# A change to a kernel

A Trainium2 kernel in raw Bass. Each change is traced through the code before it is run; then its result is given, and at the end why.

## The inputs

From the reference program:

~~~python
D_MODEL = 1024
BATCH = 1
SEQ = 512
DEPTH = 1
MEM_LEN = 256
HD = 64
SB_HEADS = 8
FOX_HEADS = 8
MEM_HEADS = 4
MEM_HD = 128
D_SB = SB_HEADS * HD
D_FOX = FOX_HEADS * HD
D_MEM = MEM_HEADS * MEM_HD
N_BRANCH = 3
D_FF = 4 * D_MODEL
BLOCK_Q = 128
EPS = 1e-6
NEG_INF = -1e30
SPLITS = (D_SB, D_SB, D_SB, D_FOX, D_FOX, D_FOX, FOX_HEADS, D_MEM, N_BRANCH * D_MODEL)
D_IN = sum(SPLITS)
CHUNK = 64
A_HEADS = 8
A_DK = 128
A_DV = 128
A_QK = A_HEADS * A_DK
A_VW = A_HEADS * A_DV
CONV_K = 4
A_CONV_CH = 2 * A_QK + A_VW
B_HEADS = 16
B_DH = 64
B_W = B_HEADS * B_DH
BAND_CHUNKS = 8
BAND_LEN = (BAND_CHUNKS + 1) * CHUNK
MAX_REL = 256
N_REL = (CHUNK - 1) + MAX_REL + 1
M_HEADS = 4
M_DH = D_MODEL // M_HEADS
D_FF_2 = ((8 * D_MODEL + 3 * 256 - 1) // (3 * 256)) * 256
IN_SPLITS = (A_QK, A_QK, A_VW, A_VW, A_HEADS, A_HEADS, B_W, B_W, B_W, D_MODEL, D_MODEL)
N_IN = sum(IN_SPLITS)
_drawn_inputs = setup_inputs
def setup_inputs(seed=0):
    out = dict(first_inputs(seed))
    for name, value in second_inputs(seed + 1).items():
        if name != "x":
            out[name + "_2"] = value
    return out
def setup_inputs(seed=0):
    import zlib
    import numpy as np
    out = dict(_drawn_inputs(seed))
    spreads = {}
    factors = {'g_mix_norm': 5.003,
     'g_mem_norm': 8.0,
     'g_fox_q': 8.0,
     'g_fox_k': 8.0,
     'g_mem_q': 8.0,
     'g_mem_k': 8.0,
     'g_mlp_norm': 3.028,
     'norm_mix_2': 7.69,
     'head_norm_2': 8.0,
     'rel_bias_2': 3.099,
     'norm_xattn_2': 8.0,
     'norm_mem_2': 8.0,
     'norm_ffn_2': 19.347,
     'norm_final_2': 8.059}
    for name, (base, spread) in spreads.items():
        noise = np.random.default_rng([zlib.crc32(name.encode()), seed]).standard_normal(out[name].shape)
        drawn = base * np.exp(spread * noise) if base else spread * noise
        out[name] = __import__('jax').numpy.asarray(drawn.astype(out[name].dtype))
    for name, factor in factors.items():
        out[name] = (out[name] * factor).astype(out[name].dtype)
    return out
~~~

## The kernel

This version passes the check below. Parts that the changes do not touch are left out, as marked.

~~~python
from collections import Counter
from contextlib import ExitStack
from dataclasses import dataclass, field
import concourse.bass as bass
from concourse import mybir
F32 = mybir.dt.float32
F32R = mybir.dt.float32r
I32 = mybir.dt.int32
BF16 = mybir.dt.bfloat16
ACT = mybir.ActivationFunctionType
ALU = mybir.AluOpType
AX = mybir.AxisListType
T = 512
# ... lines 14 to 18 left out
UNIT = 8
NEG = -1e30
VECS = [("g_mix_norm", 8), ("g_mem_norm", 8), ("g_mlp_norm", 8), ("norm_mix_2", 8), ("norm_xattn_2", 8),
        ("norm_mem_2", 8), ("norm_ffn_2", 8), ("norm_final_2", 8), ("g_fox_q", 1), ("g_fox_k", 1),
        ("g_mem_q", 1), ("g_mem_k", 1), ("head_norm_2", 1), ("conv_w_2", 96),
        ("b_forget", 8), ("a_log_2", 8), ("dt_bias_2", 8)]
VOFF = {}
for _n, _w in VECS:
# ... lines 27 to 36 stand in the diff
    r, c = i[:, None], i[None, :]
    cf = np.zeros((128, NCF), np.float32)
    def put(name, a):
        cf[:, CF[name][0]:CF[name][0] + CF[name][1]] = a
    put("ident", r == c)
    put("ones", 1.0)
    put("nones", -1.0)
    put("pair", r // 64 == c // 64)
    put("ntri", np.where(r >= c, -1.0, 0.0))
    put("tri", r <= np.arange(896)[None, :] - 384)
    put("ctri", (r <= c) & (r // 64 == c // 64))
    put("cend", r // 64 == c // 64)
    lev = []
# ... lines 50 to 63 stand in the diff
    place: str
    freed: list
    bank: int = -1
    before: list = field(default_factory=list)
@dataclass(eq=False)
class Gemm:
    name: str
    col: int
# ... lines 72 to 89 left out
class Hand:
    def __init__(self, k, engine):
        self.k, self.engine, self.tail, self.waited = k, engine, None, {}
    def up(self, name, *keys, by=1):
        sem = SEM.get(name, name)
        n = self.k.count[sem] = self.k.count[sem] + by
        for key in keys:
            self.k.values[name, key] = n
        self.tail = name, n
        return self.k.sem(sem), by
# ... lines 100 to 105 left out
class Kernel:
    def __init__(self, nc, ctx, dram, values, tails):
        self.nc, self.ctx, self.dram, self.values, self.tails = nc, ctx, dram, values, tails
        self.count, self.sems, self.open = Counter(), {}, []
        self.first = not values
# ... lines 111 to 119 left out
    def at(self, name, key):
        return self.sem(name), 1 if self.first else self.values[name, key]
# ... lines 122 to 125 left out
    def cf(self, name, a=0, n=None):
        o, w = CF[name]
        return self.cft[:, o + a:o + a + (n or w)]
    def cb(self, name):
        o, w = CB[name]
        return self.cbt[:, o:o + w]
    def sb(self, name, shape, dt=F32):
        cm = self.nc.sbuf_tensor(name, shape, dt)
        self.open.append(cm)
        return cm.__enter__()
# ... lines 136 to 138 left out
    def allocate(self):
        sb, two = self.sb, range(2)
# ... lines 141 to 168 left out
    def allocate_block1(self):
        sb, two = self.sb, range(2)
# ... lines 171 to 196 left out
    def allocate_block2(self):
        sb, two = self.sb, range(2)
        self.ya = sb("ya", [128, 8, T])
        m1 = len(self.open)
        self.oa = sb("oah", [128, 8, T], F32R), sb("oal", [128, 8, T], F32R)
        self.cx = [sb(f"cx{i}", [128, T + 3]) for i in two]
# ... lines 203 to 218 stand in the diff
        self.bq, self.bk = [sb(f"bq{i}", [128, T]) for i in two], [sb(f"bk{i}", [128, T]) for i in two]
        self.bv, self.bvT = [sb(f"bv{i}", [128, 4, 128]) for i in two], sb("bvT", [128, T])
        self.band = [sb(f"band{i}", [128, T]) for i in range(4)]
        self.bd = {n: [sb(f"bd{n}{i}", [128, w]) for i in two] for n, w in (("p", T), ("pt", T), ("st", 4), ("zb", T))}
# ... lines 223 to 225 left out
    def allocate_xattn(self):
        sb, two = self.sb, range(2)
# ... lines 228 to 235 left out
def st(kind, what, *uses):
    return kind, what, uses
# ... lines 238 to 248 left out
def pipe(items):
    tail = None
    for g, n in items:
        yield from mix(*([g] if tail is None else [g, tail]))
        tail = n
# ... lines 254 to 295 left out
class Schedule:
# ... lines 297 to 299 left out
    def gemm(self, name, col, ks, src, ev, place, freed, n=T, extra=(), **a):
# ... lines 301 to 304 left out
    def proj(self, name, col, out, place, ph, scale=1.0):
        key = (name, col, 0)
# ... lines 307 to 341 left out
        for _ in range(3):
# ... lines 343 to 349 left out
        src = ("mem", w)
# ... lines 351 to 366 left out
    def residual(self, name, src, ks, ph=None, gain=None, free=None):
# ... lines 368 to 399 left out
        r, key = k.qr[s][:], ("w_in", col, 0)
# ... lines 401 to 467 left out
    def block1(self):
# ... lines 469 to 487 left out
        gcol = (3592, 4616, 5640)
# ... lines 489 to 510 left out
    def ff1(self):
        k = self.k
        yield [st("tables", None)]
        for c in range(4):
            for m in range(8):
                name, col, t = "w_ff_up", 1024 * c + 128 * m, 8 * c + m
# ... lines 517 to 522 left out
    def gdn_scalars(self):
# ... lines 524 to 529 left out
        ub, ub2 = Use("b7", [("gs_row", 0)]), Use("b6", [("gs_row", 1)])
        rows = [Use(f"gbc{h}", self.gbc_freed(h)) for h in range(2)]
# ... lines 532 to 579 left out
    def gdn_prep(self, h):
        u = {}
        U = lambda n, place, *freed: u.setdefault(n, Use(place, list(freed)))
# ... lines 583 to 585 left out
        side = [[st("gp_eg", (h, u), U("eg", "gRk", ("gp_egc", h), ("gp_qd", h))), self.decay(h, "incl", ("gp_pt", h))],
                [st("gp_qd", (h, u), U("egc", f"ceg{c}", *self.scan_freed(h)), U("qd", f"cqd{c}", *self.scan_freed(h)),
                    U("qk", "b2", ("gp_pt", h)), U("pt", f"cpt{c}", *self.scan_freed(h)))],
                [st("gp_rk", (h, u), U("ktr", "b2", ("gp_kd", h)), U("Rk", "gRk", ("pe_wt", h)), U("kd", f"ckd{c}", *self.scan_freed(h)))],
                [st("gp_rv", (h, u), U("vtr", "b2", ("gp_rv", h)), U("Rv", "gRv", ("pe_u", h)))]]
        if h < 6:
            r = Use(f"gbc{h % 2}", self.gbc_freed(h + 2))
            side[0].append(st("gdn_rows", (h + 2, r), r))
        yield [st("gp_kk", (h, u), u["kk"], u["LT"])]
        yield [st("gp_xy", (h, u), u["ltr"], u["X"], u["Y"])] + side[0]
        for n in range(1, 6):
            yield [st("gp_P", (h, n, u), U(("P", n), "b3", ("gp_P", (h, n))), U(("p1", n), "gP", ("pe_Y", (h, n))))] + (side[n] if n < 4 else [])
            yield [st("gp_Y", (h, n, u), *([U(("Xb", n), "b5", ("gp_X", (h, n)))] if n < 5 else []),
                      U(("Yb", n), "b4", ("gp_Y", (h, n))))]
        tail = [self.decay(h + 1, "chunk", ("gp_lt", h + 1))] if h < 7 else []
        yield tail + [st("gp_uw", (h, u), U("ub", "b3", ("gp_u", h)), U("wb", "b4", ("gp_wt", h)),
                         U("u", f"cu{c}", *self.scan_freed(h)), U("wt", f"cwt{c}", *self.scan_freed(h)))]
    def decay(self, h, mask, freed):
        u = Use("gD", [freed])
        return st("decay", (h, mask, u), u)
    def scan_freed(self, h):
        return [("pe_po", (h, 7)), ("gc_u", (h, 7)), ("gc_s", (h, 6))]
    def gdn_scan(self, h):
        k, c = self.k, h % 2
        u = {"b6": Use("b6", [("gc_o", h)]), "S": Use(f"cs{c}", [("pe_po", (h, 7))]), "oT": Use("goT", [("sp_hi", ("oa", h)), ("sp_lo", ("oa", h))])}
        for _ in range(3):
# ... lines 612 to 626 left out
    def block2(self):
        k = self.k
        yield [st("lo_engine", "pool"), st("gdn_start", None)]
        yield from self.proj("w_in_2", 4096, k.goT, Use("goT", [("pe_small", "gdn")]), "mix2")
        yield from par(self.gdn_scalars(), self.gdn_proj(0))
        pre = {}
        def pre_gates(i):
            bufs = [(f"g{n}{i}", k.g3[i][n]) for n in "qkv"] + ([("gz2", k.gz[2]), ("gz0", k.gz[0])] if i else [])
# ... lines 635 to 641 stand in the diff
            if h >= 1:
                g.append(self.gdn_scan(h - 1))
            if h < 8:
                g.append(self.gdn_prep(h))
# ... lines 646 to 731 left out
        for kind, what, uses in steps:
# ... lines 733 to 772 left out
def tensor_program(k, pe):
    hand = Hand(k, "pe")
    at, up, fresh = k.at, hand.up, hand.fresh
    bank = [b[:] for b in k.banks]
    blk = [slice(128 * j, 128 * j + 128) for j in range(4)]
    def mm(out, w, r, start, stop):
        return pe.matmul(out, w, r, start=start, stop=stop, skip_group_check=True)
    def tr(out, in_):
        return pe.transpose(out, in_, k.cf("ident"))
    def free(use):
        for ref in use.before:
            if fresh(*ref):
                pe.wait_ge(*at(*ref))
# ... lines 786 to 795 left out
        if g.src in ("osb", "ofx", "ob"):
# ... lines 797 to 826 left out
    def rms(ph, use):
# ... lines 828 to 831 left out
        mm(bank[7], k.cf("ones"), k.acc[:], True, True).then_inc(*up("pe_rms", ph))
    def mem_rms(w, use):
        pe.wait_ge(*at("acc_add", (w, 7)))
        free(use)
        mm(bank[7][:, 0:NM], k.cf("ones"), (k.nm1, k.nm2)[w - 1][1][:], True, True).then_inc(*up("pe_nrms", w))
    def head_norm(o):
        pe.wait_ge(*at("hn_sq", o.no))
        free(o.u_bank)
        mm(bank[o.u_bank.bank][:, 0:o.n], o.ones, o.sq, True, True).then_inc(*up("pe_hn", o.no))
# ... lines 841 to 849 left out
    def sb_scores(o):
        p, pb, s2 = o.i, 64 * o.hh, o.i % 2
        reg = sb_regions(o)
        wait(("dve_ev", ("w_in", 128 * p, 0)), ("dve_ev", ("w_in", 512 + 128 * p, 0)), ("cb", 0))
# ... lines 854 to 869 left out
    def sb_values(o):
        pb = 64 * o.hh
# ... lines 872 to 879 left out
    def soft_bufs(o):
# ... lines 881 to 884 left out
        PT = k.sbA[o.hh][:, T:2 * T] if fox else k.bd["pt"][o.hh][:]
        return q, kk, v, P, PT
    def soft_scores(o, b):
        q, kk, _, _, _ = soft_bufs(o)
        pb, n, z = 64 * o.hh, 128 * b + 128, bank[2 + o.hh]
# ... lines 890 to 905 left out
    def soft_values(o, b):
        _, _, v, _, PT = soft_bufs(o)
        pb = 64 * o.hh
# ... lines 909 to 954 left out
    def gdn_cols(use):
# ... lines 956 to 959 left out
        mm(bank[7][:, 32:64], k.cf("cend"), a, False, True).then_inc(*up("pe_gcol", 0))
    def gdn_row(use, use2):
        free(use)
        for j in range(4):
            i = mm(bank[7][0:8, blk[j]], k.al[:, j, :], k.cf("ctri"), j == 0, True)
        i.then_inc(*up("pe_grow", 0))
        free(use2)
        pe.wait_ge(*at("gs_bl", 0))
        for j in range(4):
# ... lines 969 to 993 stand in the diff
        free(u[n + "tr"])
        for c in blk:
            i = tr(bank[2][:, c], k.g3[h % 2][n][:, c])
        i.then_inc(*up("pe_%str" % n, h))
# ... lines 998 to 1023 stand in the diff
        free(u["w", n])
        mm(bank[7][rows, 0:128], C["wt"][:, col], C["s"][:], True, True).then_inc(*up("pe_cw", (h, n)))
        mm(bank[6][:, col], C["s"][:], C["qd"][:, col], False, False)
    def scan_s(h, n, u):
        C, rows, c, col, at_ = scan_places(h, n)
        if n == 0:
            free(u["b6"])
            wait(("gp_qd", h), ("gp_pt", h), ("gp_kd", h), ("gp_u", h), ("gp_wt", h))
        uu = C["uu"][rows, :] if n else C["u"][rows, c]
        if n:
            pe.wait_ge(*at("gc_u", (h, n)))
        if n < 7:
            free(u["s", n])
            mm(bank[7][:, 128:256], C["kd"][rows, c], uu, True, True).then_inc(*up("pe_cs", (h, n)))
        mm(bank[6][:, col], uu, C["pt"][rows, at_:at_ + 64], n == 0, True).then_inc(*up("pe_po", (h, n)))
# ... lines 1039 to 1056 left out
        for use in uses:
# ... lines 1058 to 1064 left out
    for kind, a in k.order:
# ... lines 1066 to 1131 left out
def scalar_program(k, act):
    hand = Hand(k, "act")
    at, up, fresh = k.at, hand.up, hand.fresh
    bank = [b[:] for b in k.banks]
    def free(use):
        for ref in use.before:
            if fresh(*ref):
                act.wait_ge(*at(*ref))
# ... lines 1140 to 1145 left out
    def split_hi(u):
# ... lines 1147 to 1149 left out
        act.activation(k.whi[u % NSPLIT][:], k.stage[u % NSTAGE][:], ACT.Copy).then_inc(*up("whi", u))
# ... lines 1151 to 1161 left out
    def next_h(ph, i, gain, src_ref, h_free, uses):
        src = k.x[:, i, :]
        act.wait_ge(*at(*src_ref))
        if gain:
            if h_free:
                wait(("pe_w", h_free))
            act.activation(k.hh[:, i, :], src, ACT.Copy, scale=k.vec(gain, i)).then_inc(*up("h_hi", (ph, i)))
# ... lines 1169 to 1175 left out
    def rsqrt(out, ssq, scale, name, key, done, done_key):
        act.activation(out, ssq, ACT.Ln, scale=scale, bias=k.eps[:, 0:1]).then_inc(*up(name, key))
        act.wait_ge(*at(name, key))
        act.activation(out, out, ACT.Exp, scale=-0.5).then_inc(*up(done, done_key))
# ... lines 1180 to 1191 left out
    def mem_hi(w, i):
        tmp, hi = (k.nm1, k.nm2)[w - 1][2][i % 2], (k.mh1, k.mh2)[w - 1][0]
        act.wait_ge(*at("nout", (w, i)))
        act.activation(hi[:, i, :], tmp[:], ACT.Copy).then_inc(*up("sp_hi", (("mem", w), i)))
# ... lines 1196 to 1203 left out
    def turn(o):
# ... lines 1205 to 1207 left out
        src = bank[o.u_bank.bank][:, 0:128 * o.nb].rearrange("p (b c) -> p b c", c=128)
        act.activation(o.out, src, ACT.Copy).then_inc(*up("act_turn", o.no))
    def evict(g, place):
        a, o = g.a, bank[g.use.bank][:, 0:g.n]
        if g.ev == "copy":
# ... lines 1213 to 1215 left out
            act.activation(a["out"], o, ACT.Copy).then_inc(*up("act_ev", g.key))
# ... lines 1217 to 1221 left out
        elif g.ev == "up":
# ... lines 1223 to 1225 left out
            act.activation(k.u1[0][:, a["t"] % 16, :], a["b"][:], ACT.Copy).then_inc(*up("sp_hi", ("u1", a["t"])))
# ... lines 1227 to 1230 left out
        elif g.ev == "times":
# ... lines 1232 to 1234 left out
            act.activation(k.u2[0][:, a["t"] % 16, :], a["s"][:], ACT.Copy).then_inc(*up("sp_hi", ("u2", a["t"])))
    def merge(tag, m, A, ref):
# ... lines 1237 to 1240 left out
        act.activation((k.mg1 if tag == "b1" else k.mg2)[0][:, m, :], A, ACT.Copy).then_inc(*up("sp_hi", (mg, m)))
    wide = [512, 512, 256]
    def sb_log(o):
        A = k.sbA[o.hh][:]
        act.wait_ge(*at("sb_abs", o.no))
        act.activation(A, A, ACT.Exp, scale=-1.0).then_inc(*up("sb_e", o.no))
        act.wait_ge(*at("sb_e", o.no))
        act.activation(A, A, ACT.Ln, bias=1.0).then_inc(*up("sb_ln", o.no))
    def sb_weights(o):
# ... lines 1250 to 1252 left out
        for b in range(3):
            act.activation(W[:, 512 * b:512 * b + wide[b]], bank[2 + 3 * o.hh + b][:, 0:wide[b]], ACT.Exp).then_inc(*up("act_w", (o.no, b)))
    def out_hi(o):
        pb = 64 * o.hh
# ... lines 1257 to 1262 left out
        act.activation(hi[pb:pb + 64, o.i, :], src[pb:pb + 64, :], ACT.Copy).then_inc(*up("o_hi", (o.src, o.i, o.hh)))
    def soft_exp(o, b):
# ... lines 1265 to 1268 left out
        act.activation(P[:, 0:n], zb[:, 0:n], ACT.Exp, scale=0.125 if fox else 1.0, bias=s[:, 1:2], accum_out=s[:, 2:3]).then_inc(*up("sm_p", (o.no, b)))
    def soft_turn(o, b):
        n = 128 * b + 128
        PT = k.sbA[o.hh][:, T:T + n] if o.kind == "fox" else k.bd["pt"][o.hh][:, 0:n]
        free(o.uses["pt", b])
        act.wait_ge(*at("pe_pt", (o.no, b)))
        act.activation(PT, bank[4 + o.hh][:, 0:n], ACT.Copy).then_inc(*up("sm_t", (o.no, b)))
# ... lines 1276 to 1282 left out
    def pair_turn(n, u):
        for j in range(2):
            free(u["pt", j])
            wait(("mp_tr", n))
            act.activation(k.sbA[j][:, 2 * T:], half[j], ACT.Copy).then_inc(*up("mp_t", n))
    def pair_out(n, u):
        c = slice(256 * (n % 2), 256 * (n % 2) + 256)
        act.wait_ge(*at("mp_o", n))
        act.activation(k.om[0][:, n // 2, c], bank[7][:, 0:256], ACT.Copy).then_inc(*up("m_hi", (n // 2, n % 2)))
# ... lines 1292 to 1297 left out
    def cross_turn(i, b, u, n):
# ... lines 1299 to 1301 left out
        act.activation(k.xa["pt"][w][:, 0:NM], bank[4 + w][:, 0:NM], ACT.Copy).then_inc(*up("xa_t", (i, b)))
    def cross_out(i):
        wait(("pe_xo", (i, 1)), ("pe_xo", (i, 3)))
        for j in range(2):
            act.activation(k.o3[0][:, 2 * i + j, :], bank[6 + j], ACT.Copy).then_inc(*up("o_hi", ("o3", 2 * i + j)))
    def softplus(x, e, tag):
        act.wait_ge(*at("sp_abs", tag))
        act.activation(e[:], e[:], ACT.Exp, scale=-1.0).then_inc(*up("sp_e", tag))
        act.wait_ge(*at("sp_e", tag))
        act.activation(e[:], e[:], ACT.Ln, bias=1.0).then_inc(*up("sp_ln", tag))
    def forget_row(use):
        act.wait_ge(*at("pe_frow", 0))
        act.activation(k.fr[0:8, :], bank[use.bank][0:8, :], ACT.Copy, scale=-8.0).then_inc(*up("ff_row", 0))
    def gdn_in():
        softplus(k.al, k.ale, "al")
        act.activation(k.ea[:], k.vrow("a_log_2"), ACT.Exp).then_inc(*up("gs_ea", 0))
        softplus(k.be, k.bee, "be")
    def gdn_cols():
        flat = lambda t: t[:].rearrange("p b h -> p (b h)")
        act.wait_ge(*at("gs_bl", 0))
        act.activation(k.bcol[:], k.be[:], ACT.Exp).then_inc(*up("gs_bcol", 0))
        act.wait_ge(*at("pe_gcol", 0))
        act.activation(flat(k.gcol), bank[7][:, 0:32], ACT.Copy).then_inc(*up("gs_g", 0))
        act.wait_ge(*at("gs_er", 0))
        act.activation(flat(k.ercol), flat(k.ercol), ACT.Exp).then_inc(*up("gs_ercol", 0))
        act.wait_ge(*at("gs_bg", 0))
        act.activation(flat(k.bgcol), flat(k.bgcol), ACT.Exp).then_inc(*up("gs_bgcol", 0))
    def gdn_rows():
        act.wait_ge(*at("pe_grow", 0))
        act.activation(k.ya[0:8, 0, :], bank[7][0:8, :], ACT.Copy).then_inc(*up("gs_row", 0))
        act.wait_ge(*at("pe_grow", 1))
        act.activation(k.ya[0:8, 1, :], bank[6][0:8, :], ACT.Copy).then_inc(*up("gs_row", 1))
    def decay(h, mask, u):
        act.wait_ge(*at("dc_mask", (h, mask)))
        act.activation(k.gD, k.gD, ACT.Exp).then_inc(*up("decay", (h, mask)))
    def sigmoids(items, uses):
        for e, (n, g, buf, ref) in enumerate(items):
            free(uses[e])
            wait(ref)
            act.activation(k.ce[e][:], buf[:], ACT.Sigmoid).then_inc(*up("sig", (n, g)))
# ... lines 1342 to 1348 stand in the diff
        act.wait_ge(*at("pe_u", h))
        act.activation(C["u"][:], bank[3], ACT.Copy).then_inc(*up("gp_u", h))
        free(u["wt"])
        act.wait_ge(*at("pe_wt", h))
        act.activation(C["wt"][:], bank[4], ACT.Copy).then_inc(*up("gp_wt", h))
    def scan_out(h, u):
        free(u["oT"])
        act.wait_ge(*at("pe_po", (h, 7)))
        act.activation(k.goT, bank[6], ACT.Copy).then_inc(*up("gc_o", h))
    def scan_hi(h):
        act.wait_ge(*at("gs_oz", h))
        act.activation(k.oa[0][:, h, :], k.goT, ACT.Copy).then_inc(*up("sp_hi", ("oa", h)))
    for kind, a in k.order:
# ... lines 1362 to 1439 left out
def vector_program(k, dve):
    hand = Hand(k, "dve")
    at, up, fresh = k.at, hand.up, hand.fresh
    bank = [b[:] for b in k.banks]
    r4 = lambda t: t.rearrange("p (b c) -> p b c", c=128)
    def free(use):
        for ref in use.before:
            if fresh(*ref):
                dve.wait_ge(*at(*ref))
# ... lines 1449 to 1452 left out
    def tt(out, a, b, op):
        return dve.tensor_tensor(out, a, b, op)
# ... lines 1455 to 1462 left out
    def split_lo(u):
        dve.wait_ge(*at("whi", u))
        tt(k.wlo[u % NSPLIT][:], k.stage[u % NSTAGE][:], k.whi[u % NSPLIT][:].bitcast(F32), ALU.subtract).then_inc(*up("wlo_dve", u))
# ... lines 1466 to 1468 left out
    def h_lo(ph, i, gain):
        dve.wait_ge(*at("h_hi", (ph, i)))
        stt(k.hl[:, i, :], k.x[:, i, :], k.vec(gain, i), k.hh[:, i, :].bitcast(F32), ALU.mult, ALU.subtract).then_inc(*up("h_lo", (ph, i)))
    def times_r(out, ps, scale):
        return stt(out, ps, scale, k.R[:], ALU.mult, ALU.mult)
    def evict(g):
# ... lines 1475 to 1483 left out
        elif g.ev == "branch":
# ... lines 1485 to 1488 left out
            tt(A if j == 0 else a["t"], o, a["s"], ALU.mult).then_inc(*up("dve_ev", g.key))
            if j:
                dve.wait_ge(*at("dve_ev", g.key))
                tt(A, A, a["t"], ALU.add).then_inc(*up("gt_add", (a["tag"], a["m"], j)))
        elif g.ev == "res":
            m = a["m"]
            dve.wait_ge(*at("pe_w", g.key))
            tt(k.x[:, m, :], o, k.x[:, m, :], ALU.add).then_inc(*up("dve_ev", g.key))
            if a["ph"] and a["gain"]:
                h_lo(a["ph"], m, a["gain"])
        elif g.ev == "up":
            free(g.uses[0])
            dve.wait_ge(*at("pe_w", g.key))
            stt(a["b"][:], o, 0.0, k.R[:], ALU.max, ALU.mult).then_inc(*up("dve_ev", g.key))
            dve.wait_ge(*at("dve_ev", g.key))
            tt(a["b"][:], a["b"][:], a["b"][:], ALU.mult).then_inc(*up("up_sq", a["t"]))
# ... lines 1505 to 1510 left out
        elif g.ev == "times":
# ... lines 1512 to 1515 left out
            tt(a["s"][:], a["g"][:], a["s"][:], ALU.mult).then_inc(*up("ff_prod", a["t"]))
    def merge(tag, m, A, ref):
        if tag == "a2":
            dve.wait_ge(*at(*ref))
            dve.tensor_copy(k.ya[:, m, :], A).then_inc(*up("gt_copy", m))
        elif tag == "b2":
            dve.wait_ge(*at(*ref))
            tt(A, A, k.ya[:, m, :], ALU.add).then_inc(*up("gt_ya", m))
    def mem_norm(w, i, gain):
# ... lines 1525 to 1530 left out
        stt(tmp[i % 2][:], x[:, i, :], k.vec(gain, i), r[:], ALU.mult, ALU.mult).then_inc(*up("nout", (w, i)))
    def head_norm(o):
# ... lines 1533 to 1535 left out
        stt(o.out, o.raw, o.gain, o.r, ALU.mult, ALU.mult).then_inc(*up("hn_out", o.no))
# ... lines 1537 to 1550 left out
    def sb_after(o, s):
        if 0 < s < 3:
# ... lines 1553 to 1555 left out
            tt(c, c, A[:, woff[s + 1]:woff[s + 1] + n - 128], ALU.add).then_inc(*up("sb_after", (o.no, s)))
    def out_lo(o):
        pb = 64 * o.hh
        src = bank[2 + 3 * o.hh] if o.kind == "sb" else bank[6]
        hi, lo = {"osb": k.osb, "ofx": k.ofx, "ob": k.ob}[o.src]
        dve.wait_ge(*at("o_hi", (o.src, o.i, o.hh)))
        tt(lo[pb:pb + 64, o.i, :], src[pb:pb + 64, :], hi[pb:pb + 64, o.i, :].bitcast(F32), ALU.subtract).then_inc(*up("o_lo", (o.src, o.i, o.hh)))
# ... lines 1563 to 1566 left out
    def soft_max(o, b):
# ... lines 1568 to 1577 left out
        dve.tensor_scalar(s[:, 1:2], s[:, 0:1], -0.125 if fox else -1.0, None, ALU.mult).then_inc(*up("sm_nm", (o.no, b)))
    def soft_scale(o, b):
# ... lines 1580 to 1584 left out
        dve.tensor_scalar(P[:, 0:n], P[:, 0:n], s[:, 3:4], None, ALU.mult).then_inc(*up("sm_n", (o.no, b)))
    def pair_max(n, u):
# ... lines 1587 to 1590 left out
        dve.tensor_scalar(k.mmst[:, 2:4], k.mmst[:, 0:2], -128 ** -0.5, None, ALU.mult).then_inc(*up("mp_nm", n))
    def pair_scale(n, u):
# ... lines 1593 to 1595 left out
        for j in range(2):
            P = k.sbW[j][:, 2 * T:]
            dve.tensor_scalar(P, P, k.mmst[:, 6 + j:7 + j], None, ALU.mult).then_inc(*up("mp_n", (n, j)))
    def pair_out(n, u):
        c = slice(256 * (n % 2), 256 * (n % 2) + 256)
        dve.wait_ge(*at("m_hi", (n // 2, n % 2)))
        tt(k.om[1][:, n // 2, c], bank[7][:, 0:256], k.om[0][:, n // 2, c].bitcast(F32), ALU.subtract).then_inc(*up("m_lo", (n // 2, n % 2)))
    def cross_max(i, b, u, n):
# ... lines 1604 to 1609 left out
        dve.tensor_scalar(s[:, 1:2], s[:, 0:1], -1 / 16, None, ALU.mult).then_inc(*up("xa_nm", (i, b)))
    def cross_scale(i, b, u, n):
# ... lines 1612 to 1616 left out
        dve.tensor_scalar(P, P, s[:, 3:4], None, ALU.mult).then_inc(*up("xa_n", (i, b)))
    def cross_out(i):
        for j in range(2):
            t = 2 * i + j
            dve.wait_ge(*at("o_hi", ("o3", t)))
            tt(k.o3[1][:, t, :], bank[6 + j], k.o3[0][:, t, :].bitcast(F32), ALU.subtract).then_inc(*up("o_lo", ("o3", t)))
# ... lines 1623 to 1628 left out
    def softplus_end(x, e, tag, name):
        dve.wait_ge(*at("sp_ln", tag))
        stt(x[:], x[:], 0.0, e[:], ALU.min, ALU.subtract).then_inc(*up(name, 0))
# ... lines 1632 to 1637 left out
    def gdn_in(use):
# ... lines 1639 to 1642 left out
        dve.tensor_scalar(k.al[:], k.al[:], -1.0, None, ALU.mult).then_inc(*up("gs_neg", 0))
# ... lines 1644 to 1648 left out
        tt(k.al[:], k.al[:], k.ea[:].unsqueeze(1).to_broadcast([128, 4, 8]), ALU.mult).then_inc(*up("gs_al", 0))
        softplus_abs(k.be, k.bee, "be")
        softplus_end(k.be, k.bee, "be", "gs_bl")
    def gdn_cols():
        flat = lambda t: t[:].rearrange("p b h -> p (b h)")
        dve.wait_ge(*at("gs_g", 0))
        tt(flat(k.ercol), bank[7][:, 32:64], flat(k.gcol), ALU.subtract).then_inc(*up("gs_er", 0))
        dve.wait_ge(*at("gs_bl", 0))
        tt(flat(k.bgcol), flat(k.gcol), flat(k.be), ALU.add).then_inc(*up("gs_bg", 0))
    def conv(n, h, part, use):
        j = "qkv".index(n)
        o, cx, c = k.g3[h % 2][n][:], k.cx[j % 2], 8 * j + h
        w = [k.vec("conv_w_2", 24 * x + c) for x in range(4)]
        if part == 0:
            free(use)
            wait(("dve_ev", ("w_in_2", 128 * c, 0)))
            dve.tensor_scalar(o, cx[:, 0:T], w[0], None, ALU.mult).then_inc(*up("conv", (n, h, 0)))
        for x in ((1,), (2, 3))[part]:
            dve.wait_ge(*at("conv", (n, h, x - 1)))
            stt(o, cx[:, x:x + T], w[x], o, ALU.mult, ALU.add).then_inc(*up("conv", (n, h, x), *([(n, h)] if x == 3 else [])))
# ... lines 1669 to 1691 stand in the diff
        dve.wait_ge(*at("gp_eg", h))
        dve.tensor_copy(C["eg"][:], k.gRk[:, 63:T:64]).then_inc(*up("gp_egc", h))
        free(u["qd"])
        wait(("hn_out", ("l2q", h)))
        tt(C["qd"][:], q[:], k.gRk, ALU.mult).then_inc(*up("gp_qd", h))
# ... lines 1697 to 1703 stand in the diff
        dve.wait_ge(*at("pe_ktr", h))
        tt(r4(k.gRk), r4(bank[2]), bc(k.bgcol, h), ALU.mult).then_inc(*up("gp_rk", h))
        free(u["kd"])
        tt(r4(k.gcell[h % 2]["kd"][:]), r4(bank[2]), bc(k.ercol, h), ALU.mult).then_inc(*up("gp_kd", h))
    def prep_rv(h, u):
        free(u["Rv"])
        dve.wait_ge(*at("pe_vtr", h))
        tt(r4(k.gRv), r4(bank[2]), bc(k.bcol, h), ALU.mult).then_inc(*up("gp_rv", h))
# ... lines 1712 to 1724 stand in the diff
        dve.wait_ge(*at("pe_cw", (h, n)))
        tt(C["uu"][rows, :], C["u"][rows, c], bank[7][rows, 0:128], ALU.subtract).then_inc(*up("gc_u", (h, n)))
    def scan_s(h, n, u):
        if n == 7:
            return
        C = k.gcell[h % 2]
# ... lines 1731 to 1739 left out
    def final():
        dve.wait_ge(*at("r", "fin"))
        for i in range(8):
            stt(k.fout[:, i, :], k.x[:, i, :], k.vec("norm_final_2", i), k.R[:], ALU.mult, ALU.mult).then_inc(*up("fo", i))
    for kind, a in k.order:
# ... lines 1745 to 1823 left out
def pool_program(k, pool):
    hand = Hand(k, "pool")
    at, up, fresh = k.at, hand.up, hand.fresh
    def free(use):
        for ref in use.before:
            if fresh(*ref):
                pool.wait_ge(*at(*ref))
# ... lines 1831 to 1834 left out
    def tt(out, a, b, op):
        return pool.tensor_tensor(out, a, b, op)
    def feed(i, engine):
        u = i + 1
        if engine == "pool" and u < k.units:
            pool.wait_ge(*at("whi", u))
            tt(k.wlo[u % NSPLIT][:], k.stage[u % NSTAGE][:], k.whi[u % NSPLIT][:].bitcast(F32), ALU.subtract).then_inc(*up("wlo_pool", u))
    def add_square(tag, i, acc, sq):
        if i:
# ... lines 1844 to 1846 left out
            tt(acc, acc, sq, ALU.add).then_inc(*up("acc_add", (tag, i)))
    def low(key, lo, src, hi):
        pool.wait_ge(*at("sp_hi", key))
        tt(lo, src, hi.bitcast(F32), ALU.subtract).then_inc(*up("sp_lo", key))
# ... lines 1851 to 1858 left out
            t = a["t"]
            low(("u2", t), k.u2[1][:, t % 16, :], a["s"][:], k.u2[0][:, t % 16, :])
    def merge(tag, m, A, ref):
        if tag != "a2":
# ... lines 1863 to 1873 stand in the diff
        pool.wait_ge(*at("sig", (n, g)))
        tt(buf[:], buf[:], k.ce[e][:], ALU.mult).then_inc(*up("silu", (n, g)))
    def scan_gate(h):
        wait(("silu", ("z", h)))
        pool.wait_ge(*at("hn_out", ("oa", h)))
        tt(k.goT, k.goT, k.gz[h % 3][:], ALU.mult).then_inc(*up("gs_oz", h))
        low(("oa", h), k.oa[1][:, h, :], k.goT, k.oa[0][:, h, :])
    for kind, a in k.order:
# ... lines 1882 to 1885 left out
        elif kind == "consts":
            pool.wait_ge(*at("ld_cb", 0))
            pool.tensor_copy(k.cbt[:], k.cbf[:]).then_inc(*up("cb", 0))
        elif kind == "nsq":
            w, i, _ = a
            add_square(w, i, (k.nm1, k.nm2)[w - 1][1][:], k.sqb[i % 2][:, 0:NM])
        elif kind == "nout":
            w, i, _ = a
# ... lines 1894 to 1905 left out
        elif kind == "band_load":
            h, _ = a
            pool.wait_ge(*at("ld_band%d" % (h % 4), h))
            pool.memset(k.band[h % 4][0:64, 0:64], NEG).then_inc(*up("band", h))
# ... lines 1910 to 1915 left out
def sync_program(k, sp):
    hand = Hand(k, "sp")
    at, up, fresh = k.at, hand.up, hand.fresh
    d = k.dram
    def load(out, in_, name, key=0):
        sp.dma_start(out, in_).then_inc(*up(name, key, by=16))
    def free(use):
        for ref in use.before:
            if fresh(*ref):
                sp.wait_ge(*at(*ref))
# ... lines 1926 to 1947 left out
    def spread(name, h, step, n):
        src = d[name][h:h + 1]
        return bass.AP(src.tensor, src.offset, [[step, 128], *n])
    for kind, a in k.order:
# ... lines 1952 to 1955 left out
        elif kind == "load_mem":
            if a == 1:
                sp.wait_ge(*at("cb", 0))
# ... lines 1959 to 1961 left out
        elif kind == "ff_row":
            sp.wait_ge(*at("ff_row", 0))
            load(d["rowsf"], k.fr[0:8, :], "st_frow")
        elif kind == "fox_rows":
            h, use = a
            if h == 0:
                stopped("sb")
                sp.wait_ge(*at("st_frow", 0))
            free(use)
            load(k.fb[h % 4][:], spread("rowsf", h, 0, [[1, T]]), "ld_fb%d" % (h % 4), h)
# ... lines 1972 to 1985 stand in the diff
                stopped("band")
            free(use)
            load(k.band[h % 4][:], spread("toep", h, 1, [[1, T]]), "ld_band%d" % (h % 4), h)
        elif kind == "final":
            for i in range(8):
                sp.wait_ge(*at("fo", i))
                load(d["out"][:, i, :], k.fout[:, i, :], "st_out")
            sp.wait_ge(*at("st_out", 0))
def build(nc, ctx, dram, values, tails, walled=None):
# ... lines 1995 to 1998 left out
    for kind, a in k.order:
        if kind == "feed":
            k.lo_sem[a[0] + 1] = "wlo_" + a[1]
    dram["wall"] = walled or nc.dram_tensor("in_wall", (k.units, 128, UNIT * 128), F32, kind="ExternalInput").ap()
# ... lines 2003 to 2009 left out
def kernel(**inputs):
# ... lines 2011 to 2018 left out
    for name, w in VECS:
# ... lines 2020 to 2024 left out
        elif name in ("g_fox_q", "g_fox_k"):
            cols.append(np.concatenate([a.reshape(64, 1)] * 2, 0))
        else:
            cols.append(a.reshape(w, 128).T)
    arrays["vecs"] = np.ascontiguousarray(np.concatenate(cols, 1))
    rb = g["rel_bias_2"]
    arrays["toep"] = np.ascontiguousarray(np.concatenate([np.repeat(rb[:, 0:1], 64, 1), rb, np.repeat(rb[:, 319:320], 256, 1)], 1))
    values, tails = {}, {}
    for _ in range(2):
        nc = bacc.Bacc("TRN2", target_bir_lowering=False, num_devices=1)
# ... lines 2035 to 2041 stand in the diff
    wall = np.zeros((units, 128, UNIT, 128), np.float32)
    for n, (name, i, c) in enumerate(order):
        wall[n // UNIT, :, n % UNIT, :] = g[name][0][128 * i:128 * i + 128, c:c + 128]
    arrays["wall"] = wall.reshape(units, 128, UNIT * 128)
    r = run_bass_kernel_spmd(nc, [{"in_" + n: a for n, a in arrays.items()}], core_ids=[0])
    y = r.results[0]["out_y"]
    return np.ascontiguousarray(y.transpose(1, 0, 2).reshape(1024, 512).T)[None]
~~~

## The check

Each version is built for the chip and then run in the instruction-level simulator with its race detector on. The run must end, and the outputs must be finite and agree with the reference within bounds. A version can fail by a data race, a semaphore race, a deadlock, NaN or inf, wrong values, a read of memory that it has not written, or a refusal by the build. The simulator fills memory that was never written with NaN and refuses most reads of bytes that still belong to an earlier tile.

## Change 1, to the kernel above

~~~diff
--- before.py
+++ after.py
@@ -27,10 +27,11 @@
     VOFF[_n] = sum(w for _, w in VECS[:len(VOFF)])
 NVEC = sum(w for _, w in VECS)
 CF = {"ident": (0, 128), "ones": (128, 128), "nones": (256, 128), "pair": (384, 128), "ntri": (512, 128),
-      "tri": (640, 896), "ctri": (1536, 128), "cend": (1664, 128), "lev": (1792, 6 * 128), "first": (2560, 128)}
-NCF = 2560 + 128
-CB = {"ident": (0, 128), "strict": (128, 128), "causal": (256, 128), "incl": (384, 512), "chunk": (896, 512)}
-NCB = 1408
+      "tri": (640, 896), "ctri": (1536, 128), "cend": (1664, 128), "lev": (1792, 6 * 64), "first": (2176, 64),
+      "eye": (2240, 64)}
+NCF = 2240 + 64
+CB = {"ident": (0, 128), "strict": (128, 128), "causal": (256, 128), "incl": (384, 256), "chunk": (640, 256)}
+NCB = 896
 def constants():
     import numpy as np
     i = np.arange(128)
@@ -50,14 +51,15 @@
     for n in range(6):
         s = 1 << n
         lev.append((r // (2 * s) == c // (2 * s)) & (r // s % 2 == 1) & (c // s % 2 == 0))
-    put("lev", np.concatenate(lev, 1))
-    put("first", lev[0].T)
+    put("lev", np.concatenate([a[:, 0:64] | a[:, 64:128] for a in lev], 1))
+    put("first", lev[0].T[:, 0:64] | lev[0].T[:, 64:128])
+    put("eye", r % 64 == c[:, 0:64])
     cb = np.zeros((128, NCB), np.float32)
     cb[:, 0:128] = r == c
     cb[:, 128:256] = np.where(r >= c, NEG, 0.0)
     cb[:, 256:384] = np.where(c > r, NEG, 0.0)
-    cb[:, 384:896] = np.tile(np.where((c >= r) & (r // 64 == c // 64), 0.0, NEG), (1, 4))
-    cb[:, 896:1408] = np.tile(np.where((c > r) & (r // 64 == c // 64), 0.0, NEG), (1, 4))
+    cb[:, 384:640] = np.tile(np.where(c[:, 0:64] >= r % 64, 0.0, NEG), (1, 4))
+    cb[:, 640:896] = np.tile(np.where(c[:, 0:64] > r % 64, 0.0, NEG), (1, 4))
     return cf, cb
 @dataclass(eq=False)
 class Use:
@@ -203,16 +205,18 @@
         self.ce = [sb(f"ce{i}", [128, T]) for i in two]
         self.g3 = [{n: sb(f"g{n}{i}", [128, T]) for n in "qkv"} for i in two]
         self.gz = [sb(f"gz_{i}", [128, T]) for i in range(3)]
-        self.gcell = [{n: sb(f"c{n}{i}", [128, T]) for n in ("qd", "pt", "kd", "u", "wt")} for i in two]
+        self.gcell = [{n: sb(f"c{n}{i}", [128, T]) for n in ("qd", "kd", "u", "wt")} for i in two]
         for i, c in enumerate(self.gcell):
             c["s"], c["uu"], c["eg"] = sb(f"cs{i}", [128, 128]), sb(f"cuu{i}", [128, 128]), sb(f"ceg{i}", [128, 8])
-        self.gbc = [sb(f"gbc{i}", [128, 2, T]) for i in two]
+            c["pt"] = sb(f"cpt{i}", [128, 256])
+        self.gbc = [sb(f"gbc{i}", [128, 2 * T]) for i in two]
         self.al, self.be, self.ea = sb("al", [128, 4, 8]), sb("be", [128, 4, 8]), sb("ea", [128, 8])
         self.ale, self.bee = sb("ale", [128, 4, 8]), sb("bee", [128, 4, 8])
         self.bcol, self.bgcol, self.ercol = (sb(n, [128, 4, 8]) for n in ("bcol", "bgcol", "ercol"))
         self.gcol = sb("gcol", [128, 4, 8])
-        self.gD, self.gL, self.gRv, self.gRk, self.gX, self.gY, self.gP, self.goT = (self.ya[:, i, :] for i in range(8))
-        self.a2buf = [self.gcell[i][n][:] for n in ("qd", "pt", "kd") for i in two]
+        self.gRv, self.gRk, self.goT = (self.ya[:, i, :] for i in (2, 3, 7))
+        self.gD, self.gL, self.gX, self.gY, self.gP = (self.ya[:, i, 0:256] for i in (0, 1, 4, 5, 6))
+        self.a2buf = [self.gcell[i][n][:] for n in ("qd", "u", "kd") for i in two]
         self.close(m1)
         self.ob = sb("obh", [128, 8, T], F32R), sb("obl", [128, 8, T], F32R)
         m3 = len(self.open)
@@ -635,7 +639,7 @@
             for m, (place, b) in enumerate(bufs, 3 * i):
                 pre[m, 0] = b[:], place
                 yield from self.gate("w_in_2", 7184 + 128 * m, b[:], Use(place, []), "mix2")
-        yield [st("none", None, Use("gD", [("st_rows", 0)]), Use("gL", [("st_rows", 0)]))]
+        yield [st("none", None, *(Use(n, [("st_rows", 0)]) for n in ("gD", "gL")))]
         yield [self.decay(0, "chunk", ("gp_lt", 0))]
         for h in range(9):
             g = []
@@ -969,25 +973,32 @@
             mm(bank[6][0:8, blk[j]], k.al[:, j, :], k.cf("ctri"), j == 0, False)
             i = mm(bank[6][0:8, blk[j]], k.be[:, j, :], k.cf("ident"), False, True)
         i.then_inc(*up("pe_grow", 1))
-    def four(out, w, r, name, key):
-        for c in blk:
-            i = mm(out[:, c], w[:, c], r[:, c], c is blk[0], True)
+    rows = [slice(0, 64), slice(64, 128)]
+    chunks = [(b, f, slice(64 * b, 64 * b + 64), slice(128 * b + 64 * f, 128 * b + 64 * f + 64)) for b in range(4) for f in range(2)]
+    def each(out, w, r, name, key):
+        for b, f, c, _ in chunks:
+            i = mm(out[rows[f], c], w[rows[f], c], r[rows[f], c], b == 0, True)
         i.then_inc(*up(name, key))
     def prep_kk(h, u):
         kt = k.g3[h % 2]["k"][:]
         wait(("hn_out", ("l2k", h)))
         free(u["kk"])
-        four(bank[4], kt, kt, "pe_kk", h)
+        for b, f, c, t in chunks:
+            i = mm(bank[4][rows[f], c], kt[:, t], kt[:, t], b == 0, True)
+        i.then_inc(*up("pe_kk", h))
     def prep_lt(h, u):
         pe.wait_ge(*at("gp_lt", h))
         free(u["ltr"])
-        for c in blk:
-            i = tr(bank[3][:, c], k.gL[:, c])
+        for b, f, c, _ in chunks:
+            i = mm(bank[3][rows[f], c], k.gL[rows[f], c], k.cf("eye")[rows[f], :], b == 0, True)
         i.then_inc(*up("pe_ltr", h))
     def prep_qk(h, u):
+        kt, qt = k.g3[h % 2]["k"][:], k.g3[h % 2]["q"][:]
         wait(("hn_out", ("l2q", h)))
         free(u["qk"])
-        four(bank[2], k.g3[h % 2]["k"][:], k.g3[h % 2]["q"][:], "pe_qk", h)
+        for b, f, c, t in chunks:
+            i = mm(bank[2][rows[f], c], kt[:, t], qt[:, t], b == 0, True)
+        i.then_inc(*up("pe_qk", h))
     def prep_tokens(h, u, n):
         if n == "v":
             wait(("silu", ("v", h)))
@@ -998,26 +1009,30 @@
     def prep_P(h, n, u):
         pe.wait_ge(*at("gp_x0", h) if n == 1 else at("gp_X", (h, n - 1)))
         free(u["P", n])
-        four(bank[3], k.gL, k.gX, "pe_P", (h, n))
+        each(bank[3], k.gL, k.gX, "pe_P", (h, n))
     def prep_Y(h, n, u):
         pe.wait_ge(*at("gp_P", (h, n)))
         wait(("gp_y0", h) if n == 1 else ("gp_Y", (h, n - 1)))
         if n < 5:
             free(u["Xb", n])
-            four(bank[5], k.gY, k.gP, "pe_X", (h, n))
+            each(bank[5], k.gY, k.gP, "pe_X", (h, n))
         free(u["Yb", n])
-        four(bank[4], k.gP, k.gY, "pe_Y", (h, n))
+        each(bank[4], k.gP, k.gY, "pe_Y", (h, n))
     def prep_uw(h, u):
         pe.wait_ge(*at("gp_Y", (h, 5)))
         wait(("gp_rv", h))
         free(u["ub"])
-        four(bank[3], k.gY, k.gRv, "pe_u", h)
+        for b, f, c, _ in chunks:
+            i = mm(bank[3][rows[f], blk[b]], k.gY[rows[f], c], k.gRv[rows[f], blk[b]], b == 0, True)
+        i.then_inc(*up("pe_u", h))
         wait(("gp_rk", h))
         free(u["wb"])
-        four(bank[4], k.gRk, k.gY, "pe_wt", h)
+        for b, f, c, t in chunks:
+            i = mm(bank[4][:, t], k.gRk[rows[f], blk[b]], k.gY[rows[f], c], b == 0 and f == 0, True)
+        i.then_inc(*up("pe_wt", h))
     def scan_places(h, n):
         C, b, pb = k.gcell[h % 2], n // 2, 64 * (n % 2)
-        return C, slice(pb, pb + 64), blk[b], slice(64 * n, 64 * n + 64), 128 * b + pb
+        return C, slice(pb, pb + 64), blk[b], slice(64 * n, 64 * n + 64), 64 * b
     def scan_w(h, n, u):
         C, rows, c, col, _ = scan_places(h, n)
         wait(("gc_s", (h, n - 1)))
@@ -1342,7 +1357,7 @@
     def prep_eg(h, u):
         free(u["eg"])
         act.wait_ge(*at("ld_gbc%d" % (h % 2), h))
-        act.activation(k.gRk, k.gbc[h % 2][:, 0, :], ACT.Exp).then_inc(*up("gp_eg", h))
+        act.activation(k.gRk, k.gbc[h % 2][:, 0:T], ACT.Exp).then_inc(*up("gp_eg", h))
     def prep_uw(h, u):
         C = k.gcell[h % 2]
         free(u["u"])
@@ -1669,23 +1684,25 @@
     def bc(col, h):
         return col[:, :, h:h + 1].to_broadcast([128, 4, 128])
     def const4(name, n=0):
-        return k.cf(name, 128 * n, 128).unsqueeze(1).to_broadcast([128, 4, 128])
+        return k.cf(name, 64 * n, 64).unsqueeze(1).to_broadcast([128, 4, 64])
+    def c4(t):
+        return t.rearrange("p (b c) -> p b c", c=64)
     def prep_lt(h, u):
         free(u["LT"])
         dve.wait_ge(*at("decay", (h, "chunk")))
         dve.wait_ge(*at("pe_kk", h))
-        tt(k.gL, bank[4], k.gD, ALU.mult).then_inc(*up("gp_lt", h))
+        tt(k.gL, bank[4][:, 0:256], k.gD, ALU.mult).then_inc(*up("gp_lt", h))
     def prep_xy(h, u):
         free(u["Y"])
         wait(("gp_lt", h))
-        tt(r4(k.gY), r4(k.gL), const4("first"), ALU.mult).then_inc(*up("gp_y", h))
+        tt(c4(k.gY), c4(k.gL), const4("first"), ALU.mult).then_inc(*up("gp_y", h))
         dve.wait_ge(*at("gp_y", h))
-        tt(r4(k.gY), const4("ident"), r4(k.gY), ALU.subtract).then_inc(*up("gp_y0", h))
+        tt(c4(k.gY), const4("eye"), c4(k.gY), ALU.subtract).then_inc(*up("gp_y0", h))
         free(u["X"])
         dve.wait_ge(*at("pe_ltr", h))
-        tt(r4(k.gX), r4(bank[3]), const4("lev"), ALU.mult).then_inc(*up("gp_x", h))
+        tt(c4(k.gX), c4(bank[3][:, 0:256]), const4("lev"), ALU.mult).then_inc(*up("gp_x", h))
         dve.wait_ge(*at("gp_x", h))
-        tt(r4(k.gX), const4("ident"), r4(k.gX), ALU.subtract).then_inc(*up("gp_x0", h))
+        tt(c4(k.gX), const4("eye"), c4(k.gX), ALU.subtract).then_inc(*up("gp_x0", h))
     def prep_qd(h, u):
         C, q = k.gcell[h % 2], k.g3[h % 2]["q"]
         free(u["egc"])
@@ -1697,7 +1714,7 @@
         free(u["pt"])
         dve.wait_ge(*at("decay", (h, "incl")))
         dve.wait_ge(*at("pe_qk", h))
-        tt(C["pt"][:], bank[2], k.gD, ALU.mult).then_inc(*up("gp_pt", h))
+        tt(C["pt"][:], bank[2][:, 0:256], k.gD, ALU.mult).then_inc(*up("gp_pt", h))
     def prep_rk(h, u):
         wait(("gs_bgcol", 0))
         free(u["Rk"])
@@ -1712,13 +1729,13 @@
     def prep_P(h, n, u):
         free(u["p1", n])
         dve.wait_ge(*at("pe_P", (h, n)))
-        tt(r4(k.gP), r4(bank[3]), const4("lev", n), ALU.mult).then_inc(*up("gp_P", (h, n)))
+        tt(c4(k.gP), c4(bank[3][:, 0:256]), const4("lev", n), ALU.mult).then_inc(*up("gp_P", (h, n)))
     def prep_Y(h, n, u):
         if n < 5:
             dve.wait_ge(*at("pe_X", (h, n)))
-            tt(k.gX, k.gX, bank[5], ALU.subtract).then_inc(*up("gp_X", (h, n)))
+            tt(k.gX, k.gX, bank[5][:, 0:256], ALU.subtract).then_inc(*up("gp_X", (h, n)))
         dve.wait_ge(*at("pe_Y", (h, n)))
-        tt(k.gY, k.gY, bank[4], ALU.subtract).then_inc(*up("gp_Y", (h, n)))
+        tt(k.gY, k.gY, bank[4][:, 0:256], ALU.subtract).then_inc(*up("gp_Y", (h, n)))
     def scan_u(h, n, u):
         C, pb = k.gcell[h % 2], 64 * (n % 2)
         rows, c = slice(pb, pb + 64), slice(128 * (n // 2), 128 * (n // 2) + 128)
@@ -1863,11 +1880,12 @@
             hi, lo = k.mg1 if tag == "b1" else k.mg2
             low(("mg1" if tag == "b1" else "mg2", m), lo[:, m, :], A, hi[:, m, :])
     def decay(h, mask, u):
-        r4 = lambda t: t.rearrange("p (b c) -> p b c", c=128)
-        gj = k.gcol[:, :, h:h + 1].to_broadcast([128, 4, 128])
+        c4 = lambda t: t.rearrange("p (b c) -> p b c", c=64)
+        gj = k.gcol[:, :, h:h + 1].to_broadcast([128, 4, 64])
+        o = T + 256 if mask == "chunk" else T
         free(u)
         wait(("gs_g", 0), ("ld_gbc%d" % (h % 2), h))
-        tt(r4(k.gD), r4(k.gbc[h % 2][:, 1 if mask == "chunk" else 0, :]), gj, ALU.subtract).then_inc(*up("dc_sub", (h, mask)))
+        tt(c4(k.gD), c4(k.gbc[h % 2][:, o:o + 256]), gj, ALU.subtract).then_inc(*up("dc_sub", (h, mask)))
         pool.wait_ge(*at("dc_sub", (h, mask)))
         tt(k.gD, k.gD, k.cb(mask), ALU.add).then_inc(*up("dc_mask", (h, mask)))
     def silu(n, g, buf, e):
@@ -1972,14 +1990,22 @@
         elif kind == "gs_rows":
             sp.wait_ge(*at("gs_row", 0))
             sp.wait_ge(*at("gs_row", 1))
-            load(d["rows"], k.ya[0:8, 0:2, :], "st_rows")
+            load(d["rows"], k.ya[0:8, 0, :], "st_rows")
+            for f in range(2):
+                for r in range(2):
+                    src = k.ya[0:8, r, :].rearrange("p (b f j) -> p f b j", f=2, j=64)[:, f]
+                    load(d["rowsc"][:, f, r, :, :], src, "st_rows")
         elif kind == "gdn_rows":
             h, use = a
             if h == 0:
                 stopped("gdn")
                 sp.wait_ge(*at("st_rows", 0))
             free(use)
-            load(k.gbc[h % 2][:], spread("rows", h, 0, [[T, 2], [1, T]]), "ld_gbc%d" % (h % 2), h)
+            load(k.gbc[h % 2][:, 0:T], spread("rows", h, 0, [[1, T]]), "ld_gbc%d" % (h % 2), h)
+            for f in range(2):
+                src = d["rowsc"][h, f]
+                row = bass.AP(src.tensor, src.offset, [[0, 64], [1, T]])
+                load(k.gbc[h % 2][64 * f:64 * f + 64, T:2 * T], row, "ld_gbc%d" % (h % 2), h)
         elif kind == "band_load":
             h, use = a
             if h == 0:
@@ -2035,7 +2061,8 @@
         with ExitStack() as ctx:
             dram = {n: nc.dram_tensor("in_" + n, a.shape, F32, kind="ExternalInput").ap() for n, a in arrays.items()}
             dram["rowsf"] = nc.dram_tensor("rowsf", (8, T), F32, kind="Internal").ap()
-            dram["rows"] = nc.dram_tensor("rows", (8, 2, T), F32, kind="Internal").ap()
+            dram["rows"] = nc.dram_tensor("rows", (8, T), F32, kind="Internal").ap()
+            dram["rowsc"] = nc.dram_tensor("rowsc", (8, 2, 2, 4, 64), F32, kind="Internal").ap()
             dram["out"] = nc.dram_tensor("out_y", (128, 8, T), F32, kind="ExternalOutput").ap()
             order = build(nc, ctx, dram, values, tails)
     units = (len(order) + UNIT - 1) // UNIT
~~~

### Trace

1. Hunks in order.
- Constants: "lev" and "first" folded to 64 columns, new "eye", masks "incl" and "chunk" 256 wide.
- Allocation: `pt` becomes [128,256]; `gbc` becomes [128,2T]; gD, gL, gX, gY, gP are `ya[:, i, 0:256]` for i = 0,1,4,5,6; gRv and gRk move to slots 2,3; `a2buf` takes "u" in place of "pt".
- Schedule: the "none" step is rewritten with the same two Uses.
- PE: `four` becomes `each` and explicit loops of 8 matmuls into banks 2 to 5, on `rows[f]`; `at_` becomes 64*b.
- ACT: `prep_eg` reads `gbc[:, 0:T]`.
- DVE and Pool: reads narrowed to 256 columns; `decay` takes offset `o`.
- SP: five stores on `st_rows`, three loads on `ld_gbc`; new DRAM tensor `rowsc`.

2. Constants. "lev" spans 1792 to 2176, "first" 2176 to 2240, "eye" 2240 to 2304 = NCF. CB: 384+256 = 640, 640+256 = 896 = NCB. For s up to 32, `lev` lies inside 64-blocks, so the OR of both halves gives the mask at (r%64, j). `c[:, 0:64]` has shape (1,64) and broadcasts against r (128,1). `const4("lev", 5)` reads 2112 to 2176, in range.

3. DRAM layout. The store takes `ya[0:8, r, :]` as `p f b j` at `[:, f]`, shape (8,4,64), into `rowsc[:, f, r]`, shape (8,4,64). Token 128b+64f+j lands at offset 256r+64b+j of `rowsc[h, f]`. The load reads 512 contiguous elements into columns T:2T of partitions 64f onward. "incl" has o = T, so r = 0; "chunk" has o = T+256, so r = 1. The old code used row 1 for "chunk" and row 0 otherwise. `gcol[p, b, h]` belongs to token 128b+p, whose half is p//64 = f. All 8·2·2·4·64 elements are written by the four stores.

4. Semaphores. Can a wait on `st_rows` or `ld_gbc` pass early? `up` overwrites `values[name, key]` on each call, so `at("st_rows", 0)` is the count after the fifth store: 80 above the start. `ld_gbc0` for h = 0 is 48, for h = 2 it is 96, for h = 6 it is 192; only totals are waited on. The h+2 loads come after `free(use)` on `gbc_freed`, whose body is left out. `rowsc` is read only after `sp.wait_ge(*at("st_rows", 0))`. `SEM`, which could merge names, is left out. A total of 16 per DMA means every one has landed.

5. Moved aliases. gRv goes from slot 2 to slot 2, gRk from 3 to 3, gX, gY, gP stay 4,5,6 and goT 7. gD and gL overlay the store sources `ya[0:8, 0:2]` and are gated by `Use(n, [("st_rows", 0)])`, now 80. `a2buf` with "u": its users lie in the omitted schedule, so the ordering against the last scan's reads of `u` cannot be traced.

6. `prep_kk` and `prep_qk`. Operands `kt[:, t]` span 128 partitions (row tile 0), M = 64, output at partition 0 or 64. Trip (0,0): t = 0:64, out [0:64, 0:64], start. Trip (0,1): t = 64:128, out [64:128, 0:64], start. Trip (3,1): t = 448:512, out [64:128, 192:256], no start. The Trainium skill, "PSUM — Partial Sum Buffer", states that a first matmul clears written-bits only over the bank on the quadrants it writes, and that a later matmul overwrites where the bit is clear. Each half is cleared once at b = 0 and later columns overwrite. The 256 columns DVE reads are all written.

7. `each`, `prep_lt`, and the `pe_u` loop. For f = 0 the operands start at partition 0 and write partitions 0:64; for f = 1 they start at 64 and write 64:128. Two row tiles share a bank but touch quadrants {0,1} and {2,3}, which are disjoint. Values: gL.T times eye is the transpose of each 64×64 block; `eye[64:128]` is an identity because of `r % 64`. `pe_u` writes `bank[3][rows[f], blk[b]]`, which covers 128 × 512 over 8 trips; start at b = 0 for each half handles the bits.

8. The `pe_wt` loop: `mm(bank[4][:, t], k.gRk[rows[f], blk[b]], k.gY[rows[f], c], b == 0 and f == 0, True)`. Shapes: stationary 64×128, moving 64×64, output 128×64. Bits: one start clears all four quadrants, and the t ranges are disjoint, so the values would be right. Which tiles write where? Trip (0,0): operands on partitions 0:64, output bank 4, all 128 partitions, columns 0:64. Trip (0,1): operands on partitions 64:128, output bank 4, all 128 partitions, columns 64:128. The Trainium skill, "TensorE: Matmul & The Clock Gate", ties the row tile to the operands' start partition and says matmuls on distinct row groups run concurrently. The two trips are therefore different row tiles writing the same bank and the same four quadrants. No wait stands between them; the only increment is `i.then_inc(*up("pe_wt", h))` after trip (3,1). The Trainium skill, "PSUM — Partial Sum Buffer", states that different row tiles cannot access one bank at the same time, that software must synchronise them, and that such writes into one bank and quadrant raise the collision error. The pair repeats seven times per head, first at h = 0.

9. Does the passing scan contradict this? In `scan_s`, bank 6 is written from rows 0:64 at even n and rows 64:128 at odd n. Between them stand `scan_w`'s `wait(("gc_s", (h, n - 1)))`, a full-height matmul into bank 6, and `pe.wait_ge(*at("gc_u", (h, n)))`, which follows `pe_cw`, issued after the earlier bank 6 write; matmuls complete in program order. There a semaphore chain separates the row tiles. In `prep_uw` none does, and the old `four` used only full-height operands.

10. Remaining places. `C["pt"][rows, 64b:64b+64]` ends at 256 for b = 3. The masked `gD` uses `c[:, 0:64] >= r % 64`, matching the old in-chunk mask. DVE inputs all start at partition 0, with one PSUM input each. SBUF use shrinks. Neighbours: the `pe_u` loop writes bank 3 and `pe_wt` bank 4, and `pe_X` and `pe_Y` use banks 5 and 4, so no further bank is shared.

11. Weighing. Indices, masks, written-bits and semaphore totals close. The `a2buf` ordering is unseen and would come later. The fault shown by printed lines is the unsynchronised pair of row tiles writing bank 4 in the `pe_wt` loop, present on every schedule from head 0. In step 7 the row tiles share a bank on disjoint quadrants, a weaker case of the same rule that would be met earlier and fail in the same class. The forecast is a PSUM bank conflict reported as a data race.

Verdict before the run: it fails with a data race (chance of passing: 30 in 100).

### Result

The version failed with a data race.

~~~text
PsumBankConflict: PSUM bank conflict (core 0): PE WRITE(bank4) and the earlier PE WRITE(bank4) both use PSUM bank 4, partitions 0-31, and nothing orders them: the earlier instruction is PE instruction #4395 and engine PE is only synchronized with PE instructions through #4385. PSUM collision: two Tensor Engine matmuls from different row tiles (stationary operands at SBUF partitions 0 and 64, tiling mode 64x128) write the same PSUM bank quadrant (partitions 0-127 and 0-127) without ordering. The PE array runs different row tiles of one tiling mode concurrently; on trn2 this is NRT error 1004 (PSUM_COLLISION) at 4 or more fp32 columns per matmul and silently wrong sums at 1-2 columns.
Prior Instruction I-14845 :  PE Matmult wait:S[gp_Y]>=5 out=[dt.float32@bank4_set:[[512, 128], [1, 64]]] in=[dt.float32@ya_set+2560:[[4096, 64], [1, 64]], dt.float32@ya_set+1536:[[4096, 64], [1, 128]]] start_tensor_calc=True stop_tensor_calc=True tile_size=(64, 128) tile_position=(0, 0) 
Current Instruction I-14846 :  PE Matmult out=[dt.float32@bank4_set+64:[[512, 128], [1, 64]]] in=[dt.float32@ya_set+264704:[[4096, 64], [1, 64]], dt.float32@ya_set+263680:[[4096, 64], [1, 128]]] start_tensor_calc=False stop_tensor_calc=True tile_size=(64, 128) tile_position=(64, 0) 
~~~

## Trying a fix

Step 8 found it: prior I-14845 is trip (0,0), tile position (0, 0); current I-14846 is trip (0,1), position (64, 0), both on bank4. The repair needs one completed-matmul wait between the halves; grouping trips by f makes a single wait per head enough.

~~~diff
--- before.py
+++ after.py
@@ -1028,7 +1028,10 @@
         wait(("gp_rk", h))
         free(u["wb"])
-        for b, f, c, t in chunks:
-            i = mm(bank[4][:, t], k.gRk[rows[f], blk[b]], k.gY[rows[f], c], b == 0 and f == 0, True)
-        i.then_inc(*up("pe_wt", h))
+        for f in range(2):
+            if f:
+                pe.wait_ge(*at("pe_wt", (h, 0)))
+            for b, _, c, t in chunks[f::2]:
+                i = mm(bank[4][:, t], k.gRk[rows[f], blk[b]], k.gY[rows[f], c], b == 0 and f == 0, True)
+            i.then_inc(*up("pe_wt", h if f else (h, 0)))
     def scan_places(h, n):
         C, b, pb = k.gcell[h % 2], n // 2, 64 * (n % 2)
~~~

The fourth f = 0 matmul raises pe_wt to 2h+1, and every f = 1 matmul follows the wait for it. The key h then holds 2h+2, so existing waits cover both halves. The single start still comes first and clears all quadrants, and no new semaphore name is added. The remaining risk is a later fault hidden by this one, above all the a2buf ordering that is not printed; pe_po orders the last reads of u, so it weighs little. Chance of passing: 80 in 100.

The patched version passed the check.

The pass confirms that the wait removes the reported conflict, and nothing further hidden appeared; the patched version was not run on a chip. It cures the fault, giving up the overlap of the two halves. "The repair needs one completed-matmul wait" is too strong: a separate bank per half would also do. "pe_po orders the last reads of u" holds for the scan; whether the `a2buf` writers wait on it is a guess at left-out lines.

## Why change 1 failed

The message decides the case: software must order writes from different row tiles of one tiling mode into one bank quadrant, and disjoint columns do not help. Before the change, `four` multiplied 128-partition operands, so its matmuls formed a single row tile and program order was enough. A chip would be harmed: at 64 columns per matmul the message gives error 1004, not run on a chip here.

The trace in hindsight. Step 8 decided it. Step 11 is false in "a weaker case of the same rule that would be met earlier and fail in the same class": the rule is per bank quadrant, and the step 7 loops stand unchanged in the patched version, which the checker accepted. Step 7 itself was right to rest on disjoint quadrants. Three smaller slips did not touch the verdict: step 1 says that gRv and gRk move, although they keep slots 2 and 3 as step 5 finds; step 10 gives every DVE instruction one PSUM input, although three of the four in `prep_xy` have none; and step 10 ends with "no further bank is shared", although in `each` and the `pe_u` loop the two row tiles share banks 3, 4 and 5 on disjoint quadrants, as step 7 finds. Steps 4 and 5 rested on left-out lines (`gbc_freed`, `SEM`, the users of `a2buf`); the patched version keeps those changes, so the doubts are settled for the simulator alone.

To carry over. When a full-height matmul is split into operands on different row tiles, such as those starting at partitions 0 and 64, list the bank and output partitions of each piece. Pieces from different row tiles of one tiling mode that share a bank quadrant need separate banks, separate quadrants, or a wait or an explicit drain between them, even on disjoint columns.
